# A change to a kernel

A Trainium2 kernel in Tile. Each change is traced through the code before it is run; then its result is given, and at the end why.

## The inputs

From the reference program:

~~~python
D_MODEL = 1024
BATCH = 1
SEQ = 256
DEPTH = 2
CHUNK = 64
Q_BLOCK = 128
ROPE_THETA = 10000.0
RMS_EPS = 1e-6
D_FF = 2816
DA_HEADS = 4
DA_HEAD_DIM = 64
DA_V_DIM = 2 * DA_HEAD_DIM
DA_WIDTH = DA_HEADS * DA_V_DIM
ML_HEADS = 4
ML_QK_DIM = 64
ML_V_DIM = 128
ML_WIDTH = ML_HEADS * ML_V_DIM
ML_CONV = 4
ML_QK_COLS = 2 * ML_HEADS * ML_QK_DIM
MIX_WIDTH = DA_WIDTH + ML_WIDTH
COLS = (DA_HEADS * 2 * DA_HEAD_DIM, DA_HEADS * 2 * DA_HEAD_DIM, DA_WIDTH,
        ML_QK_COLS, ML_WIDTH, ML_WIDTH, 2 * ML_HEADS)
SPLIT_IDX = tuple(int(s) for s in np.cumsum(COLS)[:-1])
IN_COLS = int(sum(COLS))
kernel_name = 'hybrid_diffattn_mlstm_macaron'
_drawn_inputs = setup_inputs
def setup_inputs(seed: int = 0) -> dict:
    key = jax.random.key(seed)
    ks = jax.random.split(key, 13)
    f32 = jnp.float32
    x = jax.random.normal(ks[0], (BATCH, SEQ, D_MODEL), f32)
    ffn_w_in = jax.random.normal(ks[1], (DEPTH, 2, D_MODEL, 2 * D_FF), f32) * D_MODEL ** -0.5
    ffn_w_out = jax.random.normal(ks[2], (DEPTH, 2, D_FF, D_MODEL), f32) * D_FF ** -0.5
    norm_gains = 1.0 + 0.05 * jax.random.normal(ks[3], (DEPTH, 6, D_MODEL), f32)
    mix_w_in = jax.random.normal(ks[4], (DEPTH, D_MODEL, IN_COLS), f32) * D_MODEL ** -0.5
    mix_w_out = jax.random.normal(ks[5], (DEPTH, MIX_WIDTH, D_MODEL), f32) * MIX_WIDTH ** -0.5
    da_lambda = 0.1 * jax.random.normal(ks[6], (DEPTH, 4, DA_HEAD_DIM), f32)
    da_subln_g = 1.0 + 0.05 * jax.random.normal(ks[7], (DEPTH, DA_V_DIM), f32)
    ml_conv_w = jax.random.normal(ks[8], (DEPTH, ML_CONV, ML_QK_COLS), f32) * ML_CONV ** -0.5
    ml_conv_b = 0.01 * jax.random.normal(ks[9], (DEPTH, ML_QK_COLS), f32)
    ml_gate_b = jnp.concatenate([
        0.1 * jax.random.normal(ks[10], (DEPTH, ML_HEADS), f32),
        jax.random.uniform(ks[11], (DEPTH, ML_HEADS), f32, minval=3.0, maxval=6.0)], axis=-1)
    ml_norm_g = 1.0 + 0.05 * jax.random.normal(ks[12], (DEPTH, ML_V_DIM), f32)
    return {'x': x, 'ffn_w_in': ffn_w_in, 'ffn_w_out': ffn_w_out, 'norm_gains': norm_gains,
            'mix_w_in': mix_w_in, 'mix_w_out': mix_w_out, 'da_lambda': da_lambda,
            'da_subln_g': da_subln_g, 'ml_conv_w': ml_conv_w, 'ml_conv_b': ml_conv_b,
            'ml_gate_b': ml_gate_b, 'ml_norm_g': ml_norm_g}
def setup_inputs(seed=0):
    import zlib
    import numpy as np
    out = dict(_drawn_inputs(seed))
    spreads = {}
    factors = {'ml_conv_b': 7.249}
    for name, (base, spread) in spreads.items():
        noise = np.random.default_rng([zlib.crc32(name.encode()), seed]).standard_normal(out[name].shape)
        drawn = base * np.exp(spread * noise) if base else spread * noise
        out[name] = __import__('jax').numpy.asarray(drawn.astype(out[name].dtype))
    for name, factor in factors.items():
        out[name] = (out[name] * factor).astype(out[name].dtype)
    return out
~~~

## The kernel

This version passes the check below. Parts that the changes do not touch are left out, as marked.

~~~python
import contextlib
import math
import numpy as np
import concourse.bass as bass
from concourse import mybir
F32 = mybir.dt.float32
F32R = mybir.dt.float32r
AF = mybir.ActivationFunctionType
ALU = mybir.AluOpType
AX = mybir.AxisListType
PSUM = bass.MemoryType.PSUM
P = 128
D = 1024
S = 256
NT = S // P
L = 2
DFF = 2816
NC_FF = DFF // 256
KT = D // P
CH = P
EPS = 1e-6
BIG = -1.0e30
DEFER = 3
AHEAD = 2
AT = (0, 2, 6, 6, 7, 22, 24, 24, 24, 24, 36, 31, 24, 38, 34, 40, 40, 52, 52, 57, 61, 60, 61, 67, 67, 69, 71, 78, 74, 74, 78, 84)
FIRST = """W5 T000 T001 A000 A001 B000 B001 W1 T002 T003 H00 L00 A002 A003 B002 B003 W1 M000 H01 L01
# ... lines 27 to 29 left out
SCRATCH = 1024
FILL = 896
CFILL = 384
PIECES_FFN = 3 * NC_FF
MIX_GROUPS = (1536, 0, 512, 2048, 1024, 2560)
PIECES_MIX = 2 * len(MIX_GROUPS) + 4
PIECES_LAYER = 2 * PIECES_FFN + PIECES_MIX
C1 = (("wg", (L, KT, 8)), ("rope", (2, NT, 64)), ("convw", (L, 4, 4)), ("convb", (L, 4)),
      ("gda", (L,)), ("gml", (L,)), ("gateb", (L, 8)))
def _lam_init(l):
    return 0.8 - 0.6 * math.exp(-0.3 * l)
def _pack(inp):
# ... lines 42 to 47 left out
    def ffn(at, l, f):
        a = w_in[l, f].reshape(2, 4, P, 2, NC_FF, 256)
        a = a.transpose(4, 0, 2, 1, 3, 5).reshape(NC_FF, 2, P, 2048)
        b = w_out[l, f].reshape(NC_FF, 2, P, D).transpose(0, 2, 1, 3).reshape(NC_FF, P, 2048)
        order = [a[0, 0], a[0, 1]]
        for c in range(1, NC_FF):
            order += [a[c, 0], a[c, 1], b[c - 1]]
        for piece in order + [b[NC_FF - 1]]:
            w[at] = piece
            at += 1
    for l in range(L):
        at = l * PIECES_LAYER
        ffn(at, l, 0)
        at += PIECES_FFN
        for n, lo in enumerate(MIX_GROUPS):
            a = m_in[l][:, lo:lo + 512].reshape(2, 4, P, 512).transpose(0, 2, 1, 3)
            w[at + 2 * n:at + 2 * n + 2] = a.reshape(2, P, 2048)
# ... lines 65 to 78 left out
    inv = (f32(10000.0) ** (-np.arange(0, 64, 2, dtype=f32) / f32(64))).astype(f32)
    ang = np.arange(S, dtype=f32)[:, None] * inv[None, :]
    cos, sin = np.cos(ang).astype(f32), np.sin(ang).astype(f32)
    rope = np.stack([np.concatenate([cos, cos], 1), np.concatenate([-sin, sin], 1)])
    s = np.arange(P)[:, None]
    j = np.arange(P)[None, :]
    mask = np.where((s // CH == j // CH) & (s <= j), 0.0, BIG).astype(f32)
    first = (np.arange(S) % CH == 0)
    scan = np.stack([np.where(first, 0.0, 1.0), np.where(first, BIG, 0.0)]).astype(f32)
    def everywhere(v):
        return np.broadcast_to(np.asarray(v).reshape(1, -1), (P, np.asarray(v).size))
# ... lines 90 to 102 left out
class _Trunk:
    def __init__(self, tc, a, out, pools):
        self.tc, self.nc, self.a, self.out = tc, tc.nc, a, out
        self.const, self.wr, self.wl, self.wh, self.tr, self.k2, self.k4, self.ded, self.hp, self.sm, self.ps = pools
        self.piece_at = 0
        self.n = 0
        self.turns = []
        self.halves = 0
        self.lend = True
    def name(self, s):
        self.n += 1
        return f"{s}_{self.n}"
    TAGS = {"kwn": ("kwn", 2), "aT0": ("aT0", 1), "aT1": ("aT1", 1)}
    for _n in ("nat", "ra", "rb", "rv", "tmp", "y", "so", "xg"):
        TAGS[_n] = ("ev", 5)
    def t2(self, nm, shape=(P, 512), dt=F32):
        tag, bufs = self.TAGS.get(nm, ("k2", 4))
        return self.k2.tile(list(shape), dt, tag=tag, bufs=bufs, name=self.name(nm))
    def t4(self, nm, shape):
        return self.k4.tile(list(shape), F32, tag="k4", name=self.name(nm))
    def small(self, nm, shape, bufs=None):
        return self.sm.tile(list(shape), F32, tag=nm, name=self.name(nm))
    def junk_tile(self, n=512):
        return self.k2.tile([P, n], mybir.dt.bfloat16, tag="junk", bufs=2, name=self.name("junk"))
    def bank(self, tag, shape=(P, 512)):
        return self.ps.tile(list(shape), F32, tag=tag, name=self.name(tag))
    def bank_pin(self, shape=(P, 512)):
        return self.ps.tile(list(shape), F32, tag="pin", bufs=2, name=self.name("pin"))
    def bank_tr(self, shape=(P, 512)):
        return self.ps.tile(list(shape), F32, tag="ptr", bufs=2, name=self.name("ptr"))
    def bank_bk(self, shape=(P, 512)):
        return self.ps.tile(list(shape), F32, tag="bk", bufs=4, name=self.name("bk"))
    def constants(self):
        t = self.const.tile([P, P + L * 3 * KT], F32, name="c_0")
        self.nc.scalar.dma_start(t, self.a["c0"])
        self.ident, self.gpre = t[:, 0:P], t[:, P:]
    def constants_mix(self):
        nc, a = self.nc, self.a
        c1 = self.const.tile([P, sum(math.prod(v) for _, v in C1)], F32, name="c_1")
        self.after(nc.sync.dma_start(c1, a["c1"]), [self.load])
        at = 0
        for name, shape in C1:
            n = math.prod(shape)
            dims = " ".join("abc"[:len(shape)])
            v = c1[:, at:at + n].rearrange(f"p ({dims}) -> p {dims}", **dict(zip("abc", shape)))
            setattr(self, name, v)
            at += n
        self.scan = self.const.tile([100, 2, S], F32, name="c_scan")
        self.after(nc.sync.dma_start(self.scan.rearrange("p a b -> p (a b)"), a["scan"]), [self.load])
        for l in range(L):
            nc.gpsimd.tensor_scalar(self.gda[:, l:l + 1], self.gda[:, l:l + 1], 1.0 - _lam_init(l), None, op0=ALU.mult)
        nc.gpsimd.tensor_scalar(self.gml, self.gml, 0.5, None, op0=ALU.mult)
        self.wgc = self.const.tile([P, L, KT, 16], F32R, name="c_wgc")
        ia = nc.scalar.activation(self.wgc[:, :, :, 0:8], self.wg, AF.Copy)
        iv = nc.vector.tensor_tensor(self.wgc[:, :, :, 8:16], self.wg, self.wgc[:, :, :, 0:8].bitcast(F32), op=ALU.subtract)
        self.fold = self.const.tile([16, 8], F32, name="c_fold")
        self.after(nc.vector.tensor_tensor(self.fold, self.ident[0:16, 0:8], self.ident[0:16, 8:16], op=ALU.add), [iv])
        mraw = self.t2("mraw", (P, P))
        self.after(nc.sync.dma_start(mraw, a["mask"]), [self.load])
        self.mask = self.const.tile([P, P], F32R, name="c_mask")
        self.identr = self.const.tile([P, P], F32R, name="c_identr")
        nc.scalar.activation(self.mask, mraw, AF.Copy)
        self.after(nc.scalar.activation(self.identr, self.ident, AF.Copy), [ia])
        lamv = self.t2("lamv", (P, L, 4, 64))
        self.after(nc.sync.dma_start(lamv.rearrange("p l a b -> p l (a b)"), a["lam"].partition_broadcast(P)), [self.load])
        prod = self.t2("lamp", (P, L, 2, 64))
        nc.vector.tensor_tensor(prod, lamv[:, :, 0::2, :], lamv[:, :, 1::2, :], op=ALU.mult)
        sums = self.const.tile([P, L, 2], F32, name="c_lams")
        nc.vector.tensor_reduce(sums, prod, axis=AX.X, op=ALU.add)
        self.lamsum = sums
        self.neglam = self.const.tile([P, L], F32, name="c_neglam")
        self.g2 = self.ded.tile([P, NT, 2, 4, 32], F32, name="g2")
        nc.gpsimd.memset(self.g2, 0.0)
        self.hot = self.const.tile([100, 4], F32, name="c_hot")
        ih = nc.vector.tensor_reduce(self.hot, self.ident[0:100].rearrange("p (a b) -> p b a", a=4)[:, 0:4, :], axis=AX.X,
                                     op=ALU.add)
        self.after(ih, [iv])
        self.ul = self.ded.tile([100, S], F32R, name="ul")
        nc.gpsimd.memset(self.ul.bitcast(F32), 0.0)
        for p in (64, 96):
            nc.gpsimd.memset(self.ul[p:p + 4].bitcast(F32), 1.0)
        self.md = self.ded.tile([100, NT, 4, P], F32R, name="md")
        nc.gpsimd.memset(self.md.bitcast(F32), 0.0)
        for t in range(NT):
            i = nc.scalar.activation(self.md[0:36, t], self.hot[0:36].unsqueeze(2).broadcast_to([36, 4, P]), AF.Copy)
            self.after(i, [ia])
        self.hotp = self.const.tile([36, 2, P], F32R, name="c_hotp")
        self.after(nc.vector.tensor_copy(self.hotp.rearrange("p a (b d) -> p (a b) d", b=2),
                                         self.hot[0:36].unsqueeze(2).broadcast_to([36, 4, 64])), [iv])
        self.qk = self.ded.tile([P, 4, S], F32, name="qk")
        self.qd = self.ded.tile([P, 2, CH], F32, name="qd")
        self.vx = self.ded.tile([P, NT, 4, P + 1], F32, name="vx")
        self.wt = self.ded.tile([P, NT, 2, 2, P], F32, name="wt")
        nc.gpsimd.memset(self.vx, 1.0)
        self.xpad = self.ded.tile([P, 4, S + 3], F32, name="xpad")
        nc.gpsimd.memset(self.xpad[:, :, 0:3], 0.0)
    def after(self, ins, others):
        for o in others:
            self.tc.add_manual_dep(ins.ins, o.ins.name, mybir.DependencyInfo(
                mybir.DependencyClass.NoSync, mybir.DependencyReason.DATA), reason="turn")
    def table(self, name, last=None):
        self.loaded = self.nc.scalar.preload_act_table_set(name)
        self.after(self.loaded, self.users + ([last] if last else []))
        self.users = []
    def func(self, *args, **kw):
        i = self.nc.scalar.activation(*args, **kw)
        self.after(i, [self.loaded])
        self.users.append(i)
        return i
    def piece(self):
        parts = self.begin_piece()
        return [parts(), parts()]
    def begin_piece(self):
        nc, i = self.nc, self.piece_at
        self.piece_at += 1
        raw = self.raw_tile(i)
        self.load = nc.sync.dma_start(raw.rearrange("p a b -> p (a b)"), self.a["w"][i])
        js = iter(range(2))
        def part():
            j = next(js)
            lo, hi = self.half_tiles(i, j)
            ia = nc.scalar.activation(hi, raw[:, j], AF.Copy)
            iv = nc.vector.tensor_tensor(lo, raw[:, j], hi.bitcast(F32), op=ALU.subtract)
            for oa, ov in self.turns.pop(0) if self.turns else ():
                self.after(ia, [oa] if oa else [])
                self.after(iv, [ov] if ov else [])
            return hi, lo
        return part
    def half_tiles(self, i, j):
        pools = (self.k4, "k4", self.k4, "k4") if self.lend and self.halves % 10 in (2, 5, 8) else (self.wl, "wl", self.wh, "wh")
        self.halves += 1
        return [pools[n].tile([P, 1024], F32R, tag=pools[n + 1], name=f"{nm}_{i}_{j}") for n, nm in ((0, "wl"), (2, "wh"))]
    def raw_tile(self, i):
        return self.wr.tile([P, 2, 1024], F32, tag="wr", name=f"wr_{i}")
    def start(self):
        nc, a = self.nc, self.a
        sp, act = nc.sync, nc.scalar
        def load_x(q, t, hf, c=slice(0, 512)):
            q.dma_start(self.x[t][:, hf * 512 + c.start:hf * 512 + c.stop], a["x"][t, hf][:, c])
        def load_w(q, i, k, n=1):
            if k == 0:
                self.early[i] = self.raw_tile(i)
            q.dma_start(self.early[i].rearrange("p a b -> p (a b)")[:, k * 512:(k + n) * 512].rearrange("p (k c) -> p k c", k=n),
                        a["w"][i].rearrange("a b -> (a b)").rearrange("(k p c) -> p k c", k=4, p=P)[:, k:k + n])
        self.constants()
        load_x(sp, 0, 0, slice(0, 256))
        load_x(sp, 0, 0, slice(256, 512))
        load_w(act, 0, 0)
        load_w(sp, 0, 1)
# ... lines 252 to 260 left out
    def first_chunk(self, pins, xT):
        nc = self.nc
        ptr, th, tl, hi, lo = {}, {}, {}, {}, {}
        def T(t, hf, k):
            if k % 2 == 0:
                bank = (self.bank_pin if hf else self.bank_bk)((P, 4, P)) if k else self.bank_tr((P, 4, P))
                for j in range(k, k + 2):
                    ptr[t, hf, j] = bank[:, j, :]
            if k == 0:
                th[t, hf] = self.tr.tile([P, 4, P], F32R, tag="th", name=self.name("th"))
                tl[t, hf] = self.tr.tile([P, 4, P], F32R, tag="tl", name=self.name("tl"))
                xT[t].append((th[t, hf], tl[t, hf]))
            at = (4 * hf + k) * P
            nc.tensor.transpose(ptr[t, hf, k], self.x[t][:, at:at + P], self.ident)
        def gain(hf, k):
            return self.gpre[:, 4 * hf + k:4 * hf + k + 1]
        def A(t, hf, k):
            nc.scalar.activation(th[t, hf][:, k], ptr[t, hf, k], AF.Copy, scale=gain(hf, k))
        def B(t, hf, k):
            nc.vector.scalar_tensor_tensor(tl[t, hf][:, k], ptr[t, hf, k], gain(hf, k), th[t, hf][:, k].bitcast(F32),
                                           op0=ALU.mult, op1=ALU.subtract)
        def raw(i, k):
            return self.early[i].rearrange("p a b -> p (a b)")[:, k * 512:(k + 1) * 512]
        def H(i, k):
            if k % 2 == 0:
                lo[i, k // 2], hi[i, k // 2] = self.half_tiles(i, k // 2)
            self.cast = nc.scalar.activation(self.cols({k // 2: (hi[i, k // 2], lo[i, k // 2])}, k)[0], raw(i, k), AF.Copy)
        def L(i, k):
            wh, wl = self.cols({k // 2: (hi[i, k // 2], lo[i, k // 2])}, k)
            self.split = nc.vector.tensor_tensor(wl, raw(i, k), wh.bitcast(F32), op=ALU.subtract)
        def M(t, i, k):
            wh, wl = self.cols({k // 2: (hi[i, k // 2], lo[i, k // 2])}, k)
            xh, xl = th[t, i][:, k], tl[t, i][:, k]
            start, stop = (i, k) == (0, 0), (i, k) == (1, 3)
            nc.tensor.matmul(pins[t], xh, wh, start=start, stop=False)
            nc.tensor.matmul(pins[t], xl, wh, start=False, stop=False)
            nc.tensor.matmul(pins[t], xh, wl, start=False, stop=stop)
        ops = dict(T=T, A=A, B=B, H=H, L=L, M=M, W=self.warm)
        for step in FIRST.split():
            ops[step[0]](*(int(c) for c in step[1:]))
    def warm(self, n):
        bank = self.bank_bk()
        for _ in range(n):
            self.nc.tensor.matmul(bank, self.zero[:, 0:P], self.zero, start=True, stop=True)
    @staticmethod
    def cols(piece, k):
        c = slice((k % 2) * 512, (k % 2) * 512 + 512)
        hi, lo = piece[k // 2]
        return hi[:, c], lo[:, c]
    def mm3(self, ps, xh, xl, wh, wl, start, stop):
        mm = self.nc.tensor.matmul
        mm(ps, xh, wh, start=start, stop=False)
        mm(ps, xh, wl, start=False, stop=False)
        mm(ps, xl, wh, start=False, stop=stop)
    def rsqrt(self, ss, width=1):
        r = self.small(f"rs{width}", (P, width))
        self.nc.gpsimd.tensor_tensor(r, ss, self.half[:, :width], op=ALU.pow)
        return r
    def prenorm(self, t, gi):
        return [self.prenorm_half(t, gi, hf) for hf in range(2)]
    def prenorm_half(self, t, gi, hf):
        nc, x = self.nc, self.x[t]
        ptr = self.bank_tr((P, 4, P))
        for k in range(4):
            nc.tensor.transpose(ptr[:, k, :], x[:, (4 * hf + k) * P:(4 * hf + k + 1) * P], self.ident)
        xg = self.t2("xg", (P, 4, P))
        th = self.tr.tile([P, 4, P], F32R, tag="th", name=self.name("th"))
        tl = self.tr.tile([P, 4, P], F32R, tag="tl", name=self.name("tl"))
# ... lines 329 to 331 left out
        iv = nc.vector.tensor_tensor(tl, xg, th.bitcast(F32), op=ALU.subtract)
        self.last = (ia, iv)
        return th, tl
    def square(self, t, hf, ss):
        return self.nc.scalar.activation(self.junk_tile(), self.x[t][:, hf * 512:hf * 512 + 512], AF.Square,
                                         scale=1.0 / 32, accum_out=ss[:, hf:hf + 1])
    def rstd(self, t):
        ss = self.small("ss", (P, 2))
        for hf in range(2):
            self.square(t, hf, ss)
        return self.rsqrt_sum(ss, EPS)
    def rsqrt_sum(self, ss, eps):
        s1 = self.small("s1", (P, 1))
        self.nc.vector.scalar_tensor_tensor(s1, ss[:, 0:1], eps, ss[:, 1:2], op0=ALU.add, op1=ALU.add)
        return self.rsqrt(s1)
    def load_gpost(self, gi):
        g = self.const.tile([P, D], F32, tag="gpost", bufs=1, name=self.name("gpost"))
        self.after(self.nc.sync.dma_start(g, self.a["gpost"][gi].partition_broadcast(P)), [self.load])
        return g
    def postnorm(self, t, po, g, half, store=False):
        nc, x = self.nc, self.x[t]
        ss = self.small("ssp", (P, 2))
        tmp = [self.t2("tmp") for _ in range(2)]
        def square(hf):
            return nc.scalar.activation(self.junk_tile(), po[hf], AF.Square, scale=1.0 / (16 if half else 32),
                                        accum_out=ss[:, hf:hf + 1])
        def scaled(hf):
            nc.vector.tensor_tensor(tmp[hf], po[hf], g[:, hf * 512:hf * 512 + 512], op=ALU.mult)
        square(0)
        scaled(0)
        ia = square(1)
        r = self.rsqrt_sum(ss, EPS * (4 if half else 1))
        scaled(1)
        for lo, n in ((0, 512), (512, 256), (768, 256)) if store else ((0, 512), (512, 512)):
            c, k = slice(lo, lo + n), slice(lo % 512, lo % 512 + n)
            iv = nc.vector.scalar_tensor_tensor(x[:, c], tmp[lo // 512][:, k], r, x[:, c], op0=ALU.mult, op1=ALU.add)
            if store:
                (nc.scalar if lo == 512 else nc.sync).dma_start(self.out[t][:, c], x[:, c])
        return ia, iv
    def run(self, phases):
        xT, r, last = [], [], []
        def enter(t, ph):
            xT.append(self.prenorm(t, ph))
            last.append(self.last)
        region = contextlib.ExitStack()
        post = []
        for ph in range(phases):
            half = ph % 3 != 1
            now = (xT, r)
            seen = 0
            self.turns = [[], [], [], [], last[:1], post] if ph else []
            for step in (self.ffn if half else self.mixer)(now, ph):
                if step == "second":
                    enter(1, ph)
                    r.append(self.rstd(1))
                    self.turns = [last[1:]] * 6
                elif step == "running":
                    region.close()
                elif step == "middle":
                    if ph == 0:
                        self.constants_mix()
                elif step == "ending":
                    region.enter_context(self.tc.manual_schedule(engines={mybir.EngineType.PE}))
                elif step == "next":
                    if ph + 1 < phases:
                        xT, r, last = [], [], []
                        enter(0, ph + 1)
                else:
                    post = [self.postnorm(seen, step[1], step[2], half, ph + 1 == phases)]
                    seen += 1
                    if seen == NT and ph + 1 < phases:
                        r.append(self.rstd(0))
        region.close()
    def ffn_hidden(self, pin, r):
        nc = self.nc
        sil = self.t2("sil", (P, 256))
        self.func(sil, pin[:, 0:256], AF.Silu, scale=r)
        h = self.t2("h", (P, 256))
        nc.vector.scalar_tensor_tensor(h, pin[:, 256:512], r, sil, op0=ALU.mult, op1=ALU.mult)
        return h
    def ffn_split(self, h):
        nc = self.nc
        ptr = self.bank_tr((P, 2, P))
        for k in range(2):
            nc.tensor.transpose(ptr[:, k, :], h[:, k * P:(k + 1) * P], self.ident)
        hh = self.hp.tile([P, 2, P], F32R, tag="hh", name=self.name("hh"))
        hl = self.hp.tile([P, 2, P], F32R, tag="hl", name=self.name("hl"))
        nc.scalar.activation(hh, ptr, AF.Copy)
        nc.vector.tensor_tensor(hl, ptr, hh.bitcast(F32), op=ALU.subtract)
        return hh, hl
    def ffn_evac(self, pin, r):
        return self.ffn_split(self.ffn_hidden(pin, r))
    def ffn(self, pre, gi_post):
        xT, r = pre
        def in_piece(t, kh, pin, w):
            xh, xl = xT[t][kh]
            for k in range(4):
                self.mm3(pin, xh[:, k, :], xl[:, k, :], *self.cols(w, k),
                         start=kh == 0 and k == 0, stop=kh == 1 and k == 3)
        def out_part(c, t, h, wo):
            hh, hl = h[t]
            for hf in range(2):
                for k in range(2):
                    self.mm3(po[t][hf], hh[:, k, :], hl[:, k, :], *self.cols(wo, 2 * k + hf),
                             start=c == 0 and k == 0, stop=c == NC_FF - 1 and k == 1)
        po, pend = None, []
        if not xT:
            xT += [[], []]
            pins = [self.bank_bk() for _ in range(NT)]
            self.piece_at = 2
            with self.tc.manual_schedule(engines={mybir.EngineType.PE, mybir.EngineType.Activation, mybir.EngineType.DVE}):
                self.first_chunk(pins, xT)
            self.turns = [[(self.cast, self.split)]]
            for t in range(NT):
                ss = self.small("ss", (P, 2))
                for hf in range(2):
                    self.after(self.square(t, hf, ss), [self.cast])
                r.append(self.rsqrt_sum(ss, EPS))
            h = [self.ffn_evac(pins[t], r[t]) for t in range(NT)]
            begin = 1
        else:
            w0 = [self.piece(), self.piece()]
            w1 = [self.piece()]
            pa, pa1 = self.bank_pin(), self.bank_pin()
            in_piece(0, 0, pa, w0[0])
            in_piece(0, 1, pa, w0[1])
            ha = self.ffn_hidden(pa, r[0])
            yield "second"
            in_piece(0, 0, pa1, w1[0])
            ha = self.ffn_split(ha)
            pb = self.bank_pin()
            in_piece(1, 0, pb, w0[0])
            in_piece(1, 1, pb, w0[1])
            yield "running"
            w1.append(self.piece())
            in_piece(0, 1, pa1, w1[1])
            hb = self.ffn_evac(pb, r[1])
            pend = [(0, [ha, hb], self.piece())]
            pb1 = self.bank_pin()
            ha1 = self.ffn_evac(pa1, r[0])
            in_piece(1, 0, pb1, w1[0])
            in_piece(1, 1, pb1, w1[1])
            po = [[self.bank_bk() for _ in range(2)] for _ in range(NT)]
            for t in range(NT):
                out_part(0, t, *pend[0][1:])
            pend = []
            h = [ha1, self.ffn_evac(pb1, r[1])]
            begin = 2
        for c in range(begin, NC_FF):
            ws = [self.piece(), self.piece()]
            pend.append((c - 1, h, self.piece()))
            if c == 3:
                g = self.load_gpost(gi_post)
                yield "middle"
            pins = [self.bank_pin() for _ in range(NT)]
            for kh in range(2):
                for t in range(NT):
                    in_piece(t, kh, pins[t], ws[kh])
            if c == NC_FF - 1:
                break
            h = [self.ffn_evac(pins[t], r[t]) for t in range(NT)]
            if len(pend) == DEFER - 1 or po is None:
                if po is None:
                    po = [[self.bank_bk() for _ in range(2)] for _ in range(NT)]
                cc, hc, wo = pend.pop(0)
                for t in range(NT):
                    out_part(cc, t, hc, wo)
        yield "ending"
        h = [self.ffn_evac(pins[0], r[0]), None]
        pend.append((c, h, self.piece()))
        out_part(pend[0][0], 0, *pend[0][1:])
        h[1] = self.ffn_evac(pins[1], r[1])
        for p in pend[1:]:
            out_part(p[0], 0, *p[1:])
        yield "done", po[0], g
        for p in pend[:-1]:
            out_part(p[0], 1, *p[1:])
        yield "next"
        out_part(pend[-1][0], 1, *pend[-1][1:])
        yield "done", po[1], g
    def mixer(self, pre, gi_post):
        m = _Mixer(self, pre, gi_post // 3)
        ws = [self.piece(), self.piece()]
        self.lend = False
        ws1 = [self.piece()]
        pins, pins1 = [self.bank_pin()], [self.bank_pin()]
        m.part(0, 0, pins[0], ws[0])
        m.part(0, 1, pins[0], ws[1])
        m.gate_part(0)
        m.conv_input(0, pins[0])
        yield "second"
        m.part(0, 0, pins1[0], ws1[0])
        m.conv_input_t(0)
        pins.append(self.bank_pin())
        ws1.append(self.piece())
        m.gate_part(1)
        gpost = []
        m.traverse(self, pins[1], ws, pins1, ws1, lambda: gpost.append(self.load_gpost(gi_post)))
        gpost = gpost[0]
        self.lend = True
        ws = [self.piece() for _ in range(4)]
        po = [[self.bank_bk() for _ in range(2)] for _ in range(NT)]
        def outp(t, part, hf):
            for k in range(4):
                yh, yl = m.yT[t][part]
                self.mm3(po[t][hf], yh[:, k, :], yl[:, k, :], *self.cols(ws[2 * part + k // 2], 2 * (k % 2) + hf),
                         start=part == 0 and k == 0, stop=part == 1 and k == 3)
        outp(0, 0, 0)
        m.outputs_ml(0)
        outp(0, 0, 1)
        outp(0, 1, 0)
        m.outputs_ml(1)
        outp(0, 1, 1)
        yield "done", po[0], gpost
        outp(1, 0, 0)
        outp(1, 0, 1)
        yield "next"
        outp(1, 1, 0)
        outp(1, 1, 1)
        yield "done", po[1], gpost
    def lambdas(self):
        nc = self.nc
        self.func(self.lamsum, self.lamsum, AF.Exp)
        for i in range(L):
            n = self.neglam[:, i:i + 1]
            nc.vector.tensor_tensor(n, self.lamsum[:, i, 1:2], self.lamsum[:, i, 0:1], op=ALU.subtract)
            nc.vector.tensor_scalar(n, n, -_lam_init(i), None, op0=ALU.add)
class _Mixer:
    def __init__(self, tr, pre, l):
        self.tr, self.l = tr, l
        self.xT, self.r = pre
        self.yT = [[None, None] for _ in range(NT)]
        self.conved = None
        self.rot, self.qkT, self.so, self.p = [], [], [], {}
        self.aT, self.lsum, self.hn, self.y = [None] * NT, [None] * NT, [None] * NT, [None] * NT
        nc = tr.nc
        self.T, self.mm, self.act = nc.tensor.transpose, nc.tensor.matmul, nc.scalar.activation
        self.stt, self.tt = nc.vector.scalar_tensor_tensor, nc.vector.tensor_tensor
        self.ts = nc.vector.tensor_scalar
    def traverse(self, tr, pin, ws, pins1, ws1, load_gpost):
        steps = [(lambda k=k: self.part_step(1, k // 4, k % 4, pin, ws[k // 4])) for k in range(8)]
        late = {8: [lambda: self.conv_input(1, pin)]}
        def group(evac, pieces, pins, order=((0, 0), (0, 1), (1, 0), (1, 1))):
            for kh, t in order:
                for k in range(4):
                    steps.append(lambda t=t, kh=kh, k=k: self.part_step(t, kh, k, pins(t), pieces[kh]))
                if kh == 1:
                    late.setdefault(len(steps), []).append(lambda t=t: evac(pins(t), t))
        def new_bank():
            banks = {}
            def get(t):
                if t not in banks:
                    banks[t] = tr.bank_pin()
                return banks[t]
            return get
        b1 = {0: pins1[0]}
        def pin1(t):
            if t not in b1:
                b1[t] = tr.bank_pin()
            return b1[t]
        group(self.rope, ws1, pin1, order=((1, 0), (0, 1), (1, 1)))
        casts = []
        for evac in (self.rope, self.values_ml, self.values_da, self.output_gate):
            at = len(steps)
            pieces = [[None, None], [None, None]]
            for kh in range(2):
                begin = []
                for j in range(2):
                    def cast(kh=kh, j=j, pieces=pieces, begin=begin):
                        if not begin:
                            begin.append(tr.begin_piece())
                        pieces[kh][j] = begin[0]()
                    casts.append((at + 8 * kh + 2 * j, cast))
            group(evac, pieces, new_bank())
        stages = {}
        for at, stage in self.stages():
            stages.setdefault(at, []).append(stage)
        stages.setdefault(50, []).append(load_gpost)
        for s in range(len(steps) + 1):
            while casts and casts[0][0] <= s + AHEAD:
                casts.pop(0)[1]()
            for f in late.get(s, []) + stages.get(s, []):
# ... lines 614 to 616 left out
    def stages(self):
        return zip(AT, (
            self.gate_copy,
            self.gate_inputs,
# ... lines 621 to 651 left out
    def part(self, t, kh, pin, w):
        for k in range(4):
            self.part_step(t, kh, k, pin, w)
    def part_step(self, t, kh, k, pin, w):
        xh, xl = self.xT[t][kh]
        self.tr.mm3(pin, xh[:, k, :], xl[:, k, :], *self.tr.cols(w, k), start=kh == 0 and k == 0, stop=kh == 1 and k == 3)
    def transposed(self, a, tag="ptr"):
        ptr = self.tr.bank_tr((P, 4, P)) if tag == "ptr" else self.tr.bank_bk((P, 4, P))
        for b in range(4):
            self.T(ptr[:, b, :], a[:, b * P:(b + 1) * P], self.tr.ident)
        return ptr
    def hilo(self, ptr, gain):
        th = self.tr.tr.tile([P, 4, P], F32R, tag="th", name=self.tr.name("yh"))
        tl = self.tr.tr.tile([P, 4, P], F32R, tag="tl", name=self.tr.name("yl"))
        self.act(th, ptr, AF.Copy, scale=gain)
        self.stt(tl, ptr, gain, th.bitcast(F32), op0=ALU.mult, op1=ALU.subtract)
        return th, tl
    def conv_input(self, t, pin):
        tr = self.tr
        if t == 0:
            self.xpad = tr.xpad
        nat = tr.t2("nat")
        with tr.tc.high_priority():
            self.act(nat, pin, AF.Copy, scale=self.r[t])
        self.nat = nat
    def conv_input_t(self, t):
        self.act(self.xpad[:, :, 3 + t * P:3 + (t + 1) * P], self.transposed(self.nat), AF.Copy)
    def conv(self, blocks):
        tr, l = self.tr, self.l
        if self.conved is None:
            self.conved = tr.t4("conv", (P, 4, S))
        conv = self.conved
        for b in blocks:
            self.act(conv[:, b, :], self.xpad[:, b, 0:S], AF.Identity, scale=tr.convw[:, l, b, 0:1],
                     bias=tr.convb[:, l, b:b + 1])
            for j in range(1, 4):
                self.stt(conv[:, b, :], self.xpad[:, b, j:j + S], tr.convw[:, l, b, j:j + 1], conv[:, b, :],
                         op0=ALU.mult, op1=ALU.add)
    def conv_silu(self):
        tr, conv = self.tr, self.conved
        tr.func(tr.qk, conv, AF.Silu)
        self.q, self.kT = tr.qk[:, 0:2, :], tr.qk[:, 2:4, :]
        tr.table("exp_and_others")
    def gate_part(self, t):
        tr, l, mm = self.tr, self.l, self.mm
        if t == 0:
            self.pgt = tr.bank_bk((16, NT, P))
        for kt in range(KT):
            xh, xl = (v[:, kt % 4, :] for v in self.xT[t][kt // 4])
            mm(self.pgt[:, t, :], tr.wgc[:, l, kt, :], xh, start=kt == 0, stop=False)
            mm(self.pgt[:, t, :], tr.wgc[:, l, kt, :], xl, start=False, stop=kt == KT - 1)
    def gate_copy(self):
        self.gT = self.tr.t2("gT", (16, NT, P))
        self.tr.table("natural_log_exp_and_others", self.act(self.gT, self.pgt, AF.Copy))
    def gate_inputs(self):
        tr, l, gT = self.tr, self.l, self.gT
        pg = tr.bank_bk((P, NT, 8))
        self.gn = tr.small("gn", (P, NT, 8))
        for t in range(NT):
            self.mm(pg[:, t, :], gT[:, t, :], tr.fold, start=True, stop=True)
        for t in range(NT):
            self.stt(self.gn[:, t, :], pg[:, t, :], self.r[t], tr.gateb[:, l, :], op0=ALU.mult, op1=ALU.add)
        for t in range(NT):
            tr.nc.gpsimd.tensor_copy(tr.g2[:, t, 0, :, 0:4], self.gn[:, t, 0:4].unsqueeze(1).broadcast_to([P, 4, 4]))
    def gate_logs(self):
        tr, gn = self.tr, self.gn
        lg = self.lg = tr.small("lg", (P, NT, 4))
        self.stt(lg, gn[:, :, 4:8], -1.0, gn[:, :, 4:8], op0=ALU.mult, op1=ALU.min)
        tr.func(lg, lg, AF.Exp)
        tr.func(lg, lg, AF.Ln, bias=1.0)
        if self.l == 0:
            tr.lambdas()
    def gate_log_f(self):
        for t in range(NT):
            self.stt(self.tr.g2[:, t, 1, :, 0:4], self.gn[:, t, 4:8].unsqueeze(1).broadcast_to([P, 4, 4]), 0.0,
                     self.lg[:, t].unsqueeze(1).broadcast_to([P, 4, 4]), op0=ALU.min, op1=ALU.subtract)
    def gate_rows(self):
        tr, T, g2 = self.tr, self.T, self.tr.g2
        ptg = self.ptg = tr.bank_bk((100, 2, S))
        for i in (1, 0):
            for t in range(NT):
                T(ptg[:, i, t * P:(t + 1) * P], g2[:, t, i].rearrange("p a b -> p (a b)")[:, 0:100], tr.ident)
# ... lines 734 to 755 left out
    def gate_exps(self, t):
        tr = self.tr
        cols = slice(t * P, t * P + P)
        pe = tr.bank_bk()
        self.mm(pe, tr.ul[:, cols], tr.md[:, t].rearrange("p h j -> p (h j)"), start=True, stop=False)
        self.mm(pe, tr.identr, tr.mask.unsqueeze(1).broadcast_to([P, 4, P]), start=False, stop=True)
        eE = tr.t2("eE")
        tr.func(eE, pe, AF.Exp)
        self.eE.append(eE)
    def gate_decays(self):
        tr, tt = self.tr, self.tt
        bc, u, M = (v[0:36] for v in (self.bc, self.u, self.M))
        ex = self.ex = tr.t4("ex", (36, 2, S))
        tt(ex[:, 0, 0:CH], u[:, 0:CH], M[:, CH - 1:CH].broadcast_to([36, CH]), op=ALU.subtract)
        tt(ex[:, 0, CH:S], self.mp[0:36, 1:2].broadcast_to([36, CH]), M[:, CH:S], op=ALU.subtract)
        self.stt(ex[:, 1, :], bc, -1.0, M, op0=ALU.mult, op1=ALU.subtract)
        tr.func(ex, ex, AF.Exp)
        tr.table("silu_and_others")
        eh = self.eh = tr.t2("eh", (36, CH), F32R)
        self.act(eh, ex[:, 0, CH:S], AF.Copy)
        tt(eh[32:36], ex[32:36, 0, CH:S], eh[32:36].bitcast(F32), op=ALU.subtract)
    def weighted_qk(self):
        tr, nc = self.tr, self.tr.nc
        pdb = tr.bank_bk((P, 2, CH))
        for pr in range(2):
            self.mm(pdb[:, pr, :], tr.hotp[:, pr, :], self.eh, start=True, stop=True)
        ptn = tr.bank_bk((P, 1 + NT, 4))
        for n, row in enumerate((self.ex[0:4, 0, 0:P], self.ex[0:4, 1, 0:P], self.ex[0:4, 1, P:S])):
            self.T(ptn[:, n, :], row, tr.ident[0:4, 0:4])
        self.wem = tr.small("wem", (P, 1 + NT, 4))
# ... lines 786 to 793 left out
    def intra_weights(self):
        tr, mm = self.tr, self.mm
        pss = [tr.bank_bk((P, NT, 2, P)) for _ in range(2)]
        for t in range(NT):
            cols = slice(t * P, t * P + P)
            for pr in range(2):
                for hh in range(2):
                    rows = slice(hh * 64, hh * 64 + 64)
                    mm(pss[hh][:, t, pr, :], self.kT[rows, pr, cols], self.q[rows, pr, cols], start=True, stop=True)
        for t in range(NT):
            for hh in range(2):
                eE = self.eE[t].rearrange("p (a b j) -> p a b j", a=2, b=2)
                self.stt(tr.wt[:, t, :, hh, :], pss[hh][:, t], 0.125, eE[:, :, hh, :], op0=ALU.mult, op1=ALU.mult)
    def rope(self, pin, t):
        tr, tt = self.tr, self.tt
        v, a, b = tr.t2("rv"), tr.t2("ra"), tr.t2("rb")
        v8, a8, b8 = (i.rearrange("p (g d) -> p g d", g=8) for i in (v, a, b))
        with tr.tc.high_priority():
            self.act(v, pin, AF.Copy, scale=self.r[t])
            tt(a8, v8, tr.rope[:, 0, t, :].unsqueeze(1).broadcast_to([P, 8, 64]), op=ALU.mult)
            for lo, hi in ((0, 32), (32, 0)):
                sn = tr.rope[:, 1, t, lo:lo + 32].unsqueeze(1).broadcast_to([P, 8, 32])
                tt(b8[:, :, lo:lo + 32], v8[:, :, hi:hi + 32], sn, op=ALU.mult)
            tt(a, a, b, op=ALU.add)
        self.rot.append(a)
    def roped(self, i, t, scale):
        if t == 0:
            self.qkT.append(self.tr.t4("qkT", (P, 4, S)))
        self.act(self.qkT[i][:, :, t * P:(t + 1) * P], self.transposed(self.rot[2 * i + t]), AF.Copy, scale=scale)
    def values_da(self, pin, t):
        if t == 0:
            self.vd = self.tr.t4("vd", (P, NT, 512))
        with self.tr.tc.high_priority():
            self.act(self.vd[:, t, :], pin, AF.Copy, scale=self.r[t])
    def scores(self, t, h0):
        tr, nc = self.tr, self.tr.nc
        nk, nh = P * (t + 1), 4 // (t + 1)
        if h0 == 0:
            self.aT[t] = tr.t2(f"aT{t}", (P, t + 1, 4, P))
            self.mx = tr.small("mx", (P, 2, 4))
            self.lsum[t] = tr.small("lsum", (P, 2, 4))
        hs = slice(h0, h0 + nh)
        pcs = [tr.bank_bk((P, nh, nk)) for _ in range(2)]
        for h in range(nh):
            for c in range(2):
                rows = slice(c * 64, c * 64 + 64)
                self.mm(pcs[c][:, h, :], self.qkT[0][rows, h0 + h, t * P:(t + 1) * P],
                        self.qkT[1][rows, h0 + h, 0:nk], start=True, stop=True)
        for c in range(2):
            nc.vector.memset(pcs[c][0:64, :, nk - 64:nk], BIG)
            nc.vector.tensor_reduce(self.mx[:, c, hs], pcs[c], axis=AX.X, op=ALU.max, negate=True)
        if t:
            p = [tr.t2("p", (P, 2, nk)) for _ in range(nh)]
# ... lines 847 to 856 left out
    def combine(self, t, h0):
        tr, nc, l = self.tr, self.tr.nc, self.l
        nk, nh = P * (t + 1), 4 // (t + 1)
        hs = slice(h0, h0 + nh)
        lsum, aT = self.lsum[t], self.aT[t]
        c1 = tr.small("c1", (P, nh))
# ... lines 863 to 871 left out
    def attend(self, t):
        tr, l = self.tr, self.l
        po = tr.bank_bk((P, 4, P))
        for h in range(4):
            for kt in range(t + 1):
                self.mm(po[:, h, :], self.aT[t][:, kt, h, :], self.vd[:, kt, h * P:(h + 1) * P],
                        start=kt == 0, stop=kt == t)
        ss = tr.small("ssa", (P, 4))
        for h in range(4):
            self.act(tr.junk_tile(P), po[:, h, :], AF.Square, scale=2.0 ** -3.5, accum_out=ss[:, h:h + 1])
        l2 = tr.small("l2", (P, 4))
        self.tt(l2, self.lsum[t][:, 0, :], self.lsum[t][:, 0, :], op=ALU.mult)
        self.stt(ss, l2, EPS, ss, op0=ALU.mult, op1=ALU.add)
        sc = tr.rsqrt(ss, 4)
        y = tr.t2("y", (P, 4, P))
        self.tt(y, po, sc.unsqueeze(2).broadcast_to([P, 4, P]), op=ALU.mult)
        self.y[t] = y
    def attended(self, t):
        y = self.transposed(self.y[t].rearrange("p h e -> p (h e)"))
        self.yT[t][0] = self.hilo(y, self.tr.gda[:, self.l:self.l + 1])
    def values_ml(self, pin, t):
        with self.tr.tc.high_priority():
            self.act(self.tr.vx[:, t, :, 0:P], pin.rearrange("p (h e) -> p h e", h=4),
                                            AF.Copy, scale=self.r[t])
    def state(self):
        tr = self.tr
        pd = tr.bank_bk((P, 2, P + 1))
        for pr in range(2):
            for hh in range(2):
                self.mm(pd[hh * 64:hh * 64 + 64, pr, :], self.kwn[:, 2 * pr + hh, :], tr.vx[:, 0, 2 * pr + hh, :],
                        start=True, stop=True)
        self.C = tr.small("C", (P, 2, P + 1))
        tr.nc.vector.tensor_copy(self.C, pd)
    def numerators(self, t):
        tr, mm = self.tr, self.mm
        num = [tr.bank_bk((P, 2, P + 1)) for _ in range(2)]
        for pr in range(2):
            for hh in range(2):
                mm(num[hh][:, pr, :], tr.wt[:, t, pr, hh, :], tr.vx[:, t, 2 * pr + hh, :],
                   start=pr == 0, stop=t == 0, skip_group_check=True)
        if t:
            for pr in range(2):
                for hh in range(2):
                    rows = slice(hh * 64, hh * 64 + 64)
                    mm(num[hh][:, pr, :], tr.qd[rows, pr, :], self.C[rows, pr, :], start=False, stop=True,
                       skip_group_check=True)
        return num
    def output_gate(self, pin, t):
        tr = self.tr
        rh = tr.small("rhalf", (P, 1))
        self.ts(rh, self.r[t], 0.5, None, op0=ALU.mult)
        so = tr.t2("so", (P, 4, P))
        with tr.tc.high_priority():
            tr.func(so.rearrange("p h e -> p (h e)"), pin, AF.Tanh, scale=rh)
        self.stt(so, so, 1.0, self.hn[t], op0=ALU.add, op1=ALU.mult)
        self.so.append(so)
    def normed_ml(self, t):
        tr, act, tt = self.tr, self.act, self.tt
        num = self.numerators(t)
        ss = tr.small("ssm", (P, 4))
        dm = tr.small("dm", (P, 4))
        for h in range(4):
            act(tr.junk_tile(P), num[h % 2][:, h // 2, 0:P], AF.Square, scale=2.0 ** -3.5, accum_out=ss[:, h:h + 1])
        for hh in range(2):
            act(dm[:, hh::2], num[hh][:, :, P], AF.Abs)
        tt(dm, dm, self.wem[:, 1 + t, :], op=ALU.max)
        tt(dm, dm, dm, op=ALU.mult)
        self.stt(ss, dm, EPS, ss, op0=ALU.mult, op1=ALU.add)
        self.ts(ss, ss, 1e-37, 1e37, op0=ALU.max, op1=ALU.min)
        sc = tr.rsqrt(ss, 4)
        y = tr.t2("hn", (P, 4, P))
        for hh in range(2):
            tt(y[:, hh::2, :], num[hh][:, :, 0:P], sc[:, hh::2].unsqueeze(2).broadcast_to([P, 2, P]), op=ALU.mult)
        self.hn[t] = y
    def outputs_ml(self, t):
        y = self.transposed(self.so[t].rearrange("p h e -> p (h e)"))
        self.yT[t][1] = self.hilo(y, self.tr.gml[:, self.l:self.l + 1])
def _trunk(tc, a, out, phases=3 * L):
    nc = tc.nc
    with contextlib.ExitStack() as st:
        def pool(name, bufs, **kw):
            return st.enter_context(tc.tile_pool(name=name, bufs=bufs, **kw))
        fill = pool("fill", 1)
        fill.tile([P, FILL // 4], F32, name="fill")
        wr, wl, wh, trp, k4 = pool("wr", 3), pool("wl", 7), pool("wh", 7), pool("tr", 6), pool("k4", 6)
        hp, k2, const, ded = pool("hp", 4), pool("k2", 10), pool("const", 1), pool("ded", 1)
        const.tile([P, CFILL // 4], F32, name="cfill")
        pools = (const, wr, wl, wh, trp, k2, k4, ded, hp, pool("sm", 2), pool("ps", 1, space=PSUM))
        tr = _Trunk(tc, a, out, pools)
        tr.x = [tr.const.tile([P, D], F32, name=f"x{t}") for t in range(NT)]
        tr.early = {}
        tr.start()
        tr.users = []
        tr.table("silu_and_others")
        tr.half = tr.const.tile([P, 16], F32, name="c_half")
        nc.gpsimd.memset(tr.half, -0.5)
        tr.run(phases)
def kernel(**inputs):
    import concourse.bacc as bacc
    import concourse.tile as tile
    from concourse.bass_utils import run_bass_kernel_spmd
    nc = bacc.Bacc("TRN2", target_bir_lowering=False, num_devices=1, dynamic_dma_scratch_size=SCRATCH)
    arrays, aps = {}, {}
    for name, v in _pack(inputs).items():
        arrays[f"in_{name}_dram"] = v
        aps[name] = nc.dram_tensor(f"in_{name}_dram", v.shape, mybir.dt.from_np(v.dtype), kind="ExternalInput").ap()
    out = nc.dram_tensor("out_0_dram", (NT, P, D), F32, kind="ExternalOutput").ap()
    with tile.TileContext(nc, schedule_with_timeline_sim=True) as tc:
        _trunk(tc, aps, out)
    res = run_bass_kernel_spmd(nc, [arrays], core_ids=[0])
    return res.results[0]["out_0_dram"].reshape(1, S, D)
~~~

## The check

Each version is built for the chip and then run in the instruction-level simulator with its race detector on. The run must end, and the outputs must be finite and agree with the reference within bounds. A version can fail by a data race, a semaphore race, a deadlock, NaN or inf, wrong values, a read of memory that it has not written, or a refusal by the build. The simulator fills memory that was never written with NaN and refuses most reads of bytes that still belong to an earlier tile. Tile gives a tile its slot at its first write; tiles of one tag take their slots in the order in which the code first writes them, while other ready work may be reordered; a deadlock over slots is found when the kernel is built. The race detector takes semaphore waits and drains, with what follows from them, as order. Queue order serves between TensorE's matmuls and transposes, except in the row-tile case below; on another engine it does not order a compute instruction's write after an earlier compute instruction's read, whatever the distance. It also counts as data races, when nothing orders them, two engines on one PSUM bank and 32-partition quadrant, reads included; two matmuls from different row tiles of one tiling mode into one bank and quadrant; and two Pool instructions in which different Q7 cores both read or both write the same 16 partitions, the cores being counted from each operand's start partition. A wait on an engine's compute instruction covers its earlier compute instructions. Most reads of SBUF or PSUM bytes last written under another tensor's name are refused, padding included.

## Change 1, to the kernel above

~~~diff
--- before.py
+++ after.py
@@ -200,6 +200,11 @@
         for o in others:
             self.tc.add_manual_dep(ins.ins, o.ins.name, mybir.DependencyInfo(
                 mybir.DependencyClass.NoSync, mybir.DependencyReason.DATA), reason="turn")
+    def behind(self, ins, other):
+        step = self.nc.gpsimd.memset(self.sm.tile([1, 1], F32, tag="turn", name=self.name("turn")), 0.0)
+        for a, b in ((step, other), (ins, step)):
+            self.tc.add_manual_dep(a.ins, b.ins.name, mybir.DependencyInfo(
+                mybir.DependencyClass.Sync, mybir.DependencyReason.DATA), reason="turn")
     def table(self, name, last=None):
         self.loaded = self.nc.scalar.preload_act_table_set(name)
         self.after(self.loaded, self.users + ([last] if last else []))
@@ -434,6 +439,29 @@
                 for k in range(2):
                     self.mm3(po[t][hf], hh[:, k, :], hl[:, k, :], *self.cols(wo, 2 * k + hf),
                              start=c == 0 and k == 0, stop=c == NC_FF - 1 and k == 1)
+        last = [None] * 4
+        def rows_of(orders):
+            for pair in zip(*orders):
+                for half, (t, hf, c, h, wo) in enumerate(pair):
+                    b, rows = 2 * t + hf, slice(half * 64, half * 64 + 64)
+                    for k in range(2):
+                        for lhs, rhs in ((0, 0), (0, 1), (1, 0)):
+                            todo[half].append((b, half, po[t][hf], h[t][lhs][rows, k, :], self.cols(wo, 2 * k + hf)[rhs][rows]))
+                for both in zip(*todo):
+                    for b, half, bank, x, w in both:
+                        i = self.nc.tensor.matmul(bank, x, w, start=last[b] is None, stop=False, skip_group_check=True)
+                        if last[b] and last[b][0] != half:
+                            self.behind(i, last[b][1])
+                        last[b] = half, i
+                for v in todo:
+                    v.clear()
+        def out_rows(c, h, wo):
+            p = (c, h, wo)
+            rows_of([[(t, hf, *p) for t, hf in order] for order in
+                     (((0, 0), (0, 1), (1, 0), (1, 1)), ((1, 0), (1, 1), (0, 0), (0, 1)))])
+        def out_tile(t, ps):
+            rows_of([[(t, hf, *p) for hf in order for p in ps] for order in ((0, 1), (1, 0))])
+        todo, last = [[], []], [None] * 4
         po, pend = None, []
         if not xT:
             xT += [[], []]
@@ -472,8 +500,7 @@
             in_piece(1, 0, pb1, w1[0])
             in_piece(1, 1, pb1, w1[1])
             po = [[self.bank_bk() for _ in range(2)] for _ in range(NT)]
-            for t in range(NT):
-                out_part(0, t, *pend[0][1:])
+            out_rows(0, *pend[0][1:])
             pend = []
             h = [ha1, self.ffn_evac(pb1, r[1])]
             begin = 2
@@ -494,20 +521,15 @@
                 if po is None:
                     po = [[self.bank_bk() for _ in range(2)] for _ in range(NT)]
                 cc, hc, wo = pend.pop(0)
-                for t in range(NT):
-                    out_part(cc, t, hc, wo)
+                out_rows(cc, hc, wo)
         yield "ending"
         h = [self.ffn_evac(pins[0], r[0]), None]
         pend.append((c, h, self.piece()))
-        out_part(pend[0][0], 0, *pend[0][1:])
         h[1] = self.ffn_evac(pins[1], r[1])
-        for p in pend[1:]:
-            out_part(p[0], 0, *p[1:])
+        out_tile(0, pend)
         yield "done", po[0], g
-        for p in pend[:-1]:
-            out_part(p[0], 1, *p[1:])
         yield "next"
-        out_part(pend[-1][0], 1, *pend[-1][1:])
+        out_tile(1, pend)
         yield "done", po[1], g
     def mixer(self, pre, gi_post):
         m = _Mixer(self, pre, gi_post // 3)
@@ -954,7 +976,7 @@
         fill = pool("fill", 1)
         fill.tile([P, FILL // 4], F32, name="fill")
         wr, wl, wh, trp, k4 = pool("wr", 3), pool("wl", 7), pool("wh", 7), pool("tr", 6), pool("k4", 6)
-        hp, k2, const, ded = pool("hp", 4), pool("k2", 10), pool("const", 1), pool("ded", 1)
+        hp, k2, const, ded = pool("hp", 6), pool("k2", 10), pool("const", 1), pool("ded", 1)
         const.tile([P, CFILL // 4], F32, name="cfill")
         pools = (const, wr, wl, wh, trp, k2, k4, ded, hp, pool("sm", 2), pool("ps", 1, space=PSUM))
         tr = _Trunk(tc, a, out, pools)
~~~

### Trace

1. The diff, in order.
   - `behind` adds a Pool `memset` into a [1, 1] tile of `sm`, tag "turn" (2 slots), with Sync edges: `step` on `other`, and `ins` on `step`.
   - `rows_of`, `out_rows` and `out_tile` issue the FFN output product as K=64 matmuls on partitions 0:64 and 64:128, into the four `po` banks (tag "bk"). `last` and `todo` are per-call state.
   - In the second-chunk path and in the loop, `out_part` for both t becomes `out_rows`.
   - In the ending, `out_part(pend[0]...)` before `h[1]` goes. Everything for t=0 is `out_tile(0, pend)`, and everything for t=1 comes after "next".
   - `hp` goes from 4 to 6 slots for each of "hh" and "hl".

2. Operands. `h[t][lhs][rows, k, :]` is [64, 128] F32R, and `self.cols(wo, 2 * k + hf)[rhs][rows]` is [64, 512] F32R. Both start at partition 0 for half 0 and at 64 for half 1. Output is [128, 512] F32, 2 KiB, one bank. The list `((0, 0), (0, 1), (1, 0))` gives hi·hi, hi·lo, lo·hi, the three terms of `mm3`. Two k and two row halves cover the 256 contraction rows. The Trainium skill's tensor page allows row groups starting at 0 and 64. The memset writes SBUF, which Pool may do. Operands are legal and the sum is complete.

3. Names. `po`, `todo` and `last` are read by closures at call time, after assignment. The double assignment of `last` is harmless. `rows_of` unpacks (t, hf, c, h, wo), five values, from `(t, hf, *p)` with p of three. A `pend` entry also has three. `h[1]` is filled before `out_tile` reads it, and the last entry shares that list.

4. Can the first write of a bank clear or miss something? In the first `out_rows`, pair 1 is (0,0) with (1,0): half 0 to bank 0, half 1 to bank 2. Each side holds 6 matmuls. On trip one `last[0]` and `last[2]` are None, so both start. Pair 2 does the same for banks 1 and 3. Pair 3 sends half 0 to bank 2 and half 1 to bank 0, with `last` set, so start is False and they accumulate. Each bank is started exactly once per call of `ffn`, by whichever half comes first. The clear covers the whole bank, before any other write in it. Values hold.

5. `stop=False` throughout. The Trainium skill's PSUM page says the last flag has no observable effect and that a synchronised read in mid-group is allowed. `skip_group_check=True` is passed on these matmuls. `postnorm` reads after all writers.

6. Do different row tiles meet in one bank? Within a pair the banks are 0/2, 1/3, 2/0, 3/1, never equal. At pair 3, half 0's first matmul to bank 2 finds `last[2][0] == 1` and calls `behind(i, last[2][1])`: the memset waits for half 1's sixth matmul, and `i` waits for the memset. A wait on that matmul covers half 1's earlier ones. The five matmuls after `i` in half 0 follow it in the bank's write order. Half 1 into bank 0 is treated likewise.

7. Across calls. After `out_rows`, banks 0 and 1 were last written by half 1, banks 2 and 3 by half 0. The next call starts half 0 on bank 0: different, so `behind`. Half 1 on bank 2: different, so `behind`. For c = 3 to 9 the state repeats.
   - `out_tile(0)`: half 0 takes bank 0 for three pieces (18 matmuls), with `behind` at the first. Half 1 takes bank 1, which half 1 wrote last, so none is needed. Then they swap, each with `behind`.
   - `out_tile(1)`: half 0 on bank 2 continues its own half. Half 1 on bank 3 changes half and gets `behind`. Then the swap.

   Every change of half is closed by `if last[b] and last[b][0] != half`.

8. `behind` is called after `i` is traced, so the edge from `i` points to a later-traced memset. Is that a cycle? The chain is `other` → `step` → `i`. The step reads nothing and depends only on `other`, issued earlier on TensorE, and on its slot. `add_manual_dep` takes the target by name. In the ending region only TensorE keeps code order, and Pool is free to run the step. The graph is acyclic.

9. "turn" slots. The third memset reuses the first one's slot. Its only accessor is that first memset, so release needs no later instruction. All use partition 0 alone, so the same Q7 core writes. Nothing reads the tile.

10. "hh"/"hl" slots at the end. At c=10 `pend` is [8, 9], with four live tiles per tag. Chunk 10 adds two, giving six, and the third piece makes `pend` three long. `out_rows(7, ...)` precedes them and frees the rest. With 4 slots chunk 10 would wait on `out_tile`, which itself needs chunk 10. The `hp` hunk gives exactly 6, so this closes.

11. Weight slots. The three `wo` pieces are six half-tiles, and before the change t=1 also held the last of them until after "done". Chunk 10's `in_piece` reads precede `out_tile` and free its four. No new allocation stands between the ending and `out_tile(1)`: "next" allocates prenorm tiles, where old 4 plus new 2 "th" tiles meet the 6 slots. Prenorm of tile 0 needs only `postnorm` of `po[0]`, not `po[1]`.

12. Space. The growth is 2 tags × 2 × 1024 = 4096 bytes plus 64 for "turn". Printed pools after the change: fill 896, wr 24576, wl 28672, wh 28672, tr 24576, k4 24576, hp 12288, k2 about 28672, const about 20480, ded about 24672, sm about 3300. That is roughly 221400 of 229376, less the 1024 of scratch, leaving near 6900. `start`, `gate_chain` and others are left out, so `zero` and similar tiles (a KiB or two) cannot be added exactly. The printed lines show room.

13. Readers of `po`. In `postnorm`, ScalarE and VectorE read each bank after its final matmul, and both halves are ordered by step 7. Since `out_tile(1)` touches only banks 2 and 3, `po[0]` can be read meanwhile.

14. Weighing. No fault follows from the printed lines. Riskiest is the other row half entering a bank just written, for instance half 0 into bank 2 at pair 3. It is closed by `self.behind(i, last[b][1])`. Residual doubts are the forward edge and the unseen part of the space total. The forecast is a pass.

Verdict before the run: it passes the check (chance of passing: 75 in 100).

### Result

The version passed the check. It also gave the right result on a Trainium2 chip.

## Why change 1 passed

A near version failed with a data race:

~~~text
PsumBankConflict: PSUM bank conflict (core 0): PE WRITE(bk_57_410) and the earlier PE WRITE(bk_57_410) both use PSUM bank 3, partitions 0-31, and nothing orders them: the earlier instruction is PE instruction #144 and engine PE is only synchronized with PE instructions through #118. PSUM collision: two Tensor Engine matmuls from different row tiles (stationary operands at SBUF partitions 64 and 0, tiling mode 64x128) write the same PSUM bank quadrant (partitions 0-127 and 0-127) without ordering. The PE array runs different row tiles of one tiling mode concurrently; on trn2 this is NRT error 1004 (PSUM_COLLISION) at 4 or more fp32 columns per matmul and silently wrong sums at 1-2 columns.
[cut]
~~~

From that version to this one (the hunks that bear on the fault; 2 others are left out):

~~~diff
--- before.py
+++ after.py
@@ -201,4 +201,9 @@
             self.tc.add_manual_dep(ins.ins, o.ins.name, mybir.DependencyInfo(
                 mybir.DependencyClass.NoSync, mybir.DependencyReason.DATA), reason="turn")
+    def behind(self, ins, other):
+        step = self.nc.gpsimd.memset(self.sm.tile([1, 1], F32, tag="turn", name=self.name("turn")), 0.0)
+        for a, b in ((step, other), (ins, step)):
+            self.tc.add_manual_dep(a.ins, b.ins.name, mybir.DependencyInfo(
+                mybir.DependencyClass.Sync, mybir.DependencyReason.DATA), reason="turn")
     def table(self, name, last=None):
         self.loaded = self.nc.scalar.preload_act_table_set(name)
@@ -435,20 +440,27 @@
                     self.mm3(po[t][hf], hh[:, k, :], hl[:, k, :], *self.cols(wo, 2 * k + hf),
                              start=c == 0 and k == 0, stop=c == NC_FF - 1 and k == 1)
+        last = [None] * 4
+        def rows_of(orders):
+            for pair in zip(*orders):
+                for half, (t, hf, c, h, wo) in enumerate(pair):
+                    b, rows = 2 * t + hf, slice(half * 64, half * 64 + 64)
+                    for k in range(2):
+                        for lhs, rhs in ((0, 0), (0, 1), (1, 0)):
+                            todo[half].append((b, half, po[t][hf], h[t][lhs][rows, k, :], self.cols(wo, 2 * k + hf)[rhs][rows]))
+                for both in zip(*todo):
+                    for b, half, bank, x, w in both:
+                        i = self.nc.tensor.matmul(bank, x, w, start=last[b] is None, stop=False, skip_group_check=True)
+                        if last[b] and last[b][0] != half:
+                            self.behind(i, last[b][1])
+                        last[b] = half, i
+                for v in todo:
+                    v.clear()
         def out_rows(c, h, wo):
-            last = [None] * 4
-            for turn in range(4):
-                for k in range(2):
-                    for n, (lhs, rhs) in enumerate(((0, 0), (0, 1), (1, 0))):
-                        for half in range(2):
-                            b = (turn + 2 * half) % 4
-                            t, hf = divmod(b, 2)
-                            rows = slice(half * 64, half * 64 + 64)
-                            i = self.nc.tensor.matmul(po[t][hf], h[t][lhs][rows, k, :], self.cols(wo, 2 * k + hf)[rhs][rows],
-                                                      start=c == 0 and (turn, k, n) < (2, 0, 0) and (k, n) == (0, 0),
-                                                      stop=False, skip_group_check=True)
-                            if turn > 1 and (k, n) == (0, 0):
-                                self.tc.add_manual_dep(i.ins, last[b].ins.name, mybir.DependencyInfo(
-                                    mybir.DependencyClass.Sync, mybir.DependencyReason.DATA), reason="half")
-                            last[b] = i
+            p = (c, h, wo)
+            rows_of([[(t, hf, *p) for t, hf in order] for order in
+                     (((0, 0), (0, 1), (1, 0), (1, 1)), ((1, 0), (1, 1), (0, 0), (0, 1)))])
+        def out_tile(t, ps):
+            rows_of([[(t, hf, *p) for hf in order for p in ps] for order in ((0, 1), (1, 0))])
+        todo, last = [[], []], [None] * 4
         po, pend = None, []
         if not xT:
~~~

The rule is in the Trainium skill's PSUM page and in the message: two matmuls from different row tiles of one tiling mode may not write one bank and quadrant unordered, and TensorE queue order does not serve there.

The risk is a bank passing from one row half to the other. `if last[b] and last[b][0] != half:` finds every such change. `self.behind(i, last[b][1])` then routes the order through Pool: the memset waits for the last matmul of the other half, and `i` waits for the memset. Since `last` lives for the whole `ffn` call, changes between successive `out_rows` and `out_tile` calls are caught as well.

The near version's message shows two 64x128 matmuls, at SBUF partitions 64 and 0, both writing `bk_57_410`, with PE synchronized only through #118 although the earlier write is #144. Its lines differ in two ways that bear on this order. It made a direct PE-to-PE Sync edge, and only for `turn > 1`. So half 1 entering bank 2 at turn 0, after the previous call's half 0, had no manual edge. The message does not name the place, and each repair alone is not run.

The trace in hindsight. Steps 6 and 7 decided it, and their bank and half sequence recounts correctly.

Step 11 is false at "No new allocation stands between the ending and `out_tile(1)`": the ending calls `self.piece()` once and `ffn_evac` twice, `postnorm` takes two "tmp" tiles, and "next" runs `prenorm`.

Step 12's sum recounts to about 221400, but tiles from left-out lines (in `start` and others) are not all in it. The result settles that doubt, since the build fitted, and step 8's doubt about an edge to a later-traced memset. The trace did not ask why the order goes through Pool.

To carry over. When a matmul is split into row tiles that share PSUM banks, follow each bank through every change of row half, across calls as well as within one, and check that a completion wait (here carried by another engine's instruction) or an explicit drain stands at each.
